# A change to a kernel

A Trainium2 kernel in Tile. Each change is traced through the code before it is run; then its result is given, and at the end why.

## The inputs

From the reference program:

~~~python
D_MODEL = 1024
BATCH = 1
SEQ = 256
DEPTH = 2
D_FF = 2816
FFN_RESIDUAL = 0.5
SSD_HEADS = 16
SSD_HEAD_DIM = 64
D_SSM = SSD_HEADS * SSD_HEAD_DIM
SSD_GROUPS = 2
D_STATE = 128
CONV_WIDTH = 4
CHUNK = 128
CONV_CH = D_SSM + 2 * SSD_GROUPS * D_STATE
POOL_WINDOWS = (2, 4, 8, 16)
POOL_GROUP = 256
D_POOL = POOL_GROUP * len(POOL_WINDOWS)
IN_PROJ = D_SSM + CONV_CH + SSD_HEADS + D_POOL
D_MIX_EVEN = D_SSM + D_POOL
ATTN_HEADS = 16
ATTN_KV_HEADS = 4
ATTN_GROUP = ATTN_HEADS // ATTN_KV_HEADS
ATTN_HEAD_DIM = 64
WINDOW = 128
BLOCK = 128
QKV_DIM = (ATTN_HEADS + 2 * ATTN_KV_HEADS) * ATTN_HEAD_DIM
MEM_LEN = 256
MEM_HEADS = 4
MEM_HEAD_DIM = D_MODEL // MEM_HEADS
EPS = 1e-6
N_EVEN = (DEPTH + 1) // 2
N_ODD = DEPTH // 2
kernel_name = "hybrid_ssd_pool_swa_macaron_trunk"
~~~

The reference program's inputs, by name, type and shape:

~~~text
x: float32 [1, 256, 1024]
mem: float32 [1, 256, 1024]
mem_norm: float32 [1024]
mem_wkv: float32 [1024, 2048]
mem_knorm: float32 [256]
ffn1_norm: float32 [2, 1024]
ffn1_wi: float32 [2, 1024, 5632]
ffn1_wo: float32 [2, 2816, 1024]
mix_norm: float32 [2, 1024]
ssd_in_proj: float32 [1, 1024, 3600]
ssd_conv_w: float32 [1, 4, 1536]
ssd_conv_b: float32 [1, 1536]
ssd_dt_bias: float32 [1, 16]
ssd_a_log: float32 [1, 16]
ssd_d: float32 [1, 16]
ssd_norm: float32 [1, 1024]
pool_w: float32 [1, 4, 256, 256]
pool_scale: float32 [1, 1024]
even_out_proj: float32 [1, 2048, 1024]
attn_wqkv: float32 [1, 1024, 1536]
attn_bqkv: float32 [1, 1536]
attn_qnorm: float32 [1, 64]
attn_knorm: float32 [1, 64]
attn_sinks: float32 [1, 16]
attn_wo: float32 [1, 1024, 1024]
attn_bo: float32 [1, 1024]
xattn_norm: float32 [2, 1024]
xattn_wq: float32 [2, 1024, 1024]
xattn_qnorm: float32 [2, 256]
xattn_wo: float32 [2, 1024, 1024]
ffn2_norm: float32 [2, 1024]
ffn2_wi: float32 [2, 1024, 5632]
ffn2_wo: float32 [2, 2816, 1024]
~~~

## The kernel

This version passes the check below. Parts that the changes do not touch are left out, as marked.

~~~python
import math
from contextlib import ExitStack
import concourse.bass as bass
import concourse.tile as tile
from concourse import mybir
from concourse._compat import with_exitstack
F32 = mybir.dt.float32
F32R = mybir.dt.float32r
I32 = mybir.dt.int32
AF = mybir.ActivationFunctionType
ALU = mybir.AluOpType
AX = mybir.AxisListType
PSUM = bass.MemoryType.PSUM
P = 128
D = 1024
NT = 256
KT = 8
DFF = 2816
NFF = 22
EPS = 1e-6
# ... lines 21 to 37 stand in the diff
def constant_columns(np):
    c = np.zeros((P, C_END), np.float32)
    i = np.arange(P)
    c[:, C_TRI:C_TRI + P] = i[:, None] <= i[None, :]
# ... lines 42 to 49 left out
class Trunk:
# ... lines 51 to 54 left out
        self.rawp = pool("raw", 3)
        self.wp = pool("wsplit", 5)
        self.xp = pool("resid", 1)
        self.sp = pool("small", 2)
        self.mm = pool("mm", 4, space=PSUM)
        self.aux = pool("aux", 4, space=PSUM)
    def bank(self, name="mmb"):
        return self.mm.tile([P, 512], F32, tag="mm", name=name)
    def abank(self, name="auxb"):
        return self.aux.tile([P, 512], F32, tag="aux", name=name)
    def load(self, src, a, b):
        raw = self.rawp.tile([P, a, b], F32, tag="raw", name="raw")
        self.nc.sync.dma_start(out=raw, in_=src)
        return raw
    def split(self, raw, a, b):
        nc = self.nc
        hi = self.wp.tile([P, a, b], F32R, tag="whi", name="whi")
        lo = self.wp.tile([P, a, b], F32R, tag="wlo", name="wlo")
        nc.scalar.copy(hi, raw)
# ... lines 74 to 80 stand in the diff
    def load_chunk(self, by_part=False):
# ... lines 82 to 93 stand in the diff
        def get(k, c, n=P):
            hi, lo = units[k // step]
            return hi[:, k % step, c:c + n], lo[:, k % step, c:c + n]
        self.ready.append(get)
        parts = [lambda u=u: part(u) for u in range(0, ka, step)]
        return (loads, parts) if by_part else parts
    def take(self):
        while self.started < min(self.taken + 2, len(self.chunks)):
            self.start_chunk()
        self.taken += 1
        return self.ready[self.taken - 1]
    def defer(self, key, fn, i=None, plus=0):
        lag = LAGS[key] if i is None else LAGS[key][i]
        self.tasks.append((self.now + lag + plus, fn))
    def tick(self, n=1):
# ... lines 109 to 118 stand in the diff
        due = sorted((t for t in self.tasks if which(t[0])), key=lambda t: t[0])
        self.tasks = [t for t in self.tasks if not which(t[0])]
        for _, fn in due:
            fn()
        self.in_task = False
    def flush(self):
        while self.tasks:
            first = min(t[0] for t in self.tasks)
            self.run_tasks(lambda due: due == first)
    def mm3(self, ps, w, x, start, stop, then=None):
        mm = self.nc.tensor.matmul
        (wh, wl), (xh, xl) = w, x
        mm(ps, lhsT=wh, rhs=xh, start=start, stop=False, skip_group_check=True)
        mm(ps, lhsT=wh, rhs=xl, start=False, stop=False, skip_group_check=True)
        mm(ps, lhsT=wl, rhs=xh, start=False, stop=stop, skip_group_check=True)
# ... lines 134 to 139 stand in the diff
        order = ([(g, k) for k in range(KT) for g in groups] if late
                 else [(g, k) for g in groups for k in range(KT)])
        for (ps, get, c, first), k in order:
            self.mm3(ps, get(k, c), self.hk(k), first and k == 0, k == 7,
                     then if k == 7 and ps is groups[-1][0] else None)
    def rsqrt(self, v, n, y=None, scale=1.0):
# ... lines 146 to 164 left out
    def rstd(self, acc, n, pool, tag, name='', then=None, wide=True):
        nc = self.nc
        r = self.sp.tile([P, 2], F32, tag="rcol", name="rcol")
        rb = pool.tile([P, NT], F32, tag=tag, name="rb", bufs=2) if wide else None
        dg = self.sp.tile([P, 2, P], F32, tag="diag", name="diag", bufs=1) if wide else None
# ... lines 170 to 176 left out
            v = self.sp.tile([P, 2], F32, tag="var", name="var")
# ... lines 178 to 187 left out
        def spread():
            bc = self.abank("rbc")
            for b in range(2):
                nc.tensor.matmul(bc[:, b * P:(b + 1) * P], lhsT=self.ones, rhs=dg[:, b, :],
                                 start=True, stop=True)
            nc.scalar.copy(rb, bc[:, :NT])
            if then:
                then()
# ... lines 196 to 201 left out
    def square_into(self, acc, src, first):
        nc = self.nc
        if first:
            nc.scalar.activation(acc, src, AF.Square)
            return
# ... lines 207 to 275 stand in the diff
            dma = (nc.gpsimd if gi else nc.scalar).dma_start
            at = 0
            for name, n in group:
                self.ofs[name] = (gi, at)
                if name == "bq":
                    dma(out=rows[at:at + n, :], in_=a["attn_bqkv"][0, :D].rearrange("(r c) -> r c", c=P))
# ... lines 282 to 284 left out
                else:
# ... lines 286 to 288 left out
                    src = (v.rearrange("l (r c) -> (l r) c", c=P) if len(v.shape) == 2
                           else v.rearrange("(r c) -> r c", c=P))
                    dma(out=rows[at:at + n, :], in_=src)
                at += n
            cols = cp.tile([P, at], F32, name=f"cols{gi}")
            self.cols.append(cols)
            if gi:
# ... lines 296 to 302 stand in the diff
        self.dist = cst[:, C_DIST:C_DIST + 2 * P]
        self.cnt = cst[:, C_CNT:C_CNT + 64].rearrange("p (k t) -> p k t", t=16)
        self.blk = cst[:, C_BLK:C_BLK + 2]
    def turn(self, cols, rows, n):
        ps = self.abank("colT")
        self.nc.tensor.transpose(ps[:, :n], rows[:n, :], self.idn[:n, :n])
        self.nc.vector.tensor_copy(cols, ps[:, :n])
# ... lines 310 to 446 stand in the diff
        dtb = sml("dtb", [P, 2, 16])
        expa = sml("expa", [P, 2, 16])
        for c in range(2):
            nc.scalar.dma_start(out=dtb[:, c, :], in_=a["ssd_dt_bias"].to_broadcast([P, 16]))
            nc.scalar.dma_start(out=expa[:, c, :], in_=a["ssd_a_log"].to_broadcast([P, 16]))
# ... lines 452 to 455 left out
        st = self.ssd = {}
        bc = sml("bc", [P, 4, NT])
# ... lines 458 to 492 left out
            c = ep.tile([P, NT], F32, tag="cc", name="cc", bufs=3)
# ... lines 494 to 519 left out
        w, ps = self.take(), self.abank("dt")[:, :NT]
        self.project([(ps, w, 0, True)], then=lambda: nc.scalar.copy(d16, ps[:16]))
# ... lines 522 to 526 left out
    def mixer(self, gain, es_steps, after):
        nc, a = self.nc, self.a
        with ExitStack() as es:
            ap = es.enter_context(self.tc.tile_pool(name="mix", bufs=1, reuse_waits="tile"))
            zp = es.enter_context(self.tc.tile_pool(name="mixz", bufs=2, reuse_waits="tile"))
            hs = es.enter_context(ExitStack())
            hp = hs.enter_context(self.tc.tile_pool(name="heads", bufs=1, reuse_waits="tile"))
            y = ap.tile([P, 8, NT], F32, name="y")
            xsn = hp.tile([P, 2, D], F32, name="xsn")
            p_hi8, p_lo8 = (ap.tile([P, 8, NT], F32R, name=n) for n in ("p_hi8", "p_lo8"))
# ... lines 537 to 545 left out
            def turn(j):
                ps = self.abank("xsN")
                for t in range(2):
                    for c in range(2):
                        nc.tensor.transpose(ps[:, c * 256 + t * P:c * 256 + (t + 1) * P],
                                            y[:, 2 * j + t, c * P:(c + 1) * P], self.idn)
                nc.scalar.copy(xsn[:, :, 256 * j:256 * j + 256], ps.rearrange("p (c n) -> p c n", c=2))
# ... lines 553 to 583 left out
            tp = ts.enter_context(self.tc.tile_pool(name="mixt", bufs=2, reuse_waits="tile"))
# ... lines 585 to 621 left out
            for f in range(8):
                if f == 6:
# ... lines 624 to 626 left out
                    kp = es.enter_context(self.tc.tile_pool(name="yn", bufs=1, reuse_waits="tile"))
                    y_hi, y_lo = (kp.tile([P, 8, NT], F32R, name=n) for n in ("y_hi", "y_lo"))
# ... lines 629 to 633 left out
                nc.scalar.activation(z, ps, AF.Silu)
                nc.vector.tensor_tensor(out=y[:, f, :], in0=y[:, f, :], in1=z, op=ALU.mult)
                if f % 4 == 0:
                    gacc = zp.tile([P, NT], F32, tag="gacc", name="gacc")
                self.square_into(gacc, y[:, f, :], f % 4 == 0)
                if f % 4 == 3:
# ... lines 640 to 657 stand in the diff
            self.plan(w_in[:, c:c + 256], KT, 256, 4)
        self.plan(pool_w.rearrange("g k c -> (g k) c"), 8, 256, 4)
        for c in [2576 + 256 * j for j in range(4)] + [256 * j for j in range(4)]:
# ... lines 661 to 684 stand in the diff
        for c in range(2):
            nc.tensor.transpose(ps[:, 16 * c:16 * c + 16], d16[:, c * P:(c + 1) * P], self.idn[:16, :16])
        v, e, s, s2, dt = (sml(n, [P, 2, 16]) for n in ("v", "e", "s", "s2", "dt"))
        V = nc.vector
        V.tensor_tensor(out=v, in0=ps[:, :32].rearrange("p (c h) -> p c h", c=2), in1=dtb, op=ALU.add)
# ... lines 690 to 704 left out
    def decays(self, adt, sml):
        nc, V = self.nc, self.nc.vector
        ps = self.abank("acs")
# ... lines 708 to 718 left out
        V.tensor_tensor(out=at_lo, in0=pt[:16, :NT], in1=at_hi.bitcast(F32), op=ALU.subtract)
        return acs, off, at_hi, at_lo
    def put(self, hi, lo, ps, g):
        nc = self.nc
        nc.scalar.activation(hi, ps, AF.Identity, scale=g)
# ... lines 724 to 730 stand in the diff
        sq = mp.tile([P, D], F32, name="msq")
        ss = mp.tile([P, 2], F32, name="mss")
        for b in range(2):
            nc.scalar.activation(sq, raw[:, b, :], AF.Square, accum_out=ss[:, b:b + 1])
        nc.vector.tensor_scalar(out=ss, in0=ss, scalar1=1.0 / D, scalar2=EPS, op0=ALU.mult, op1=ALU.add)
# ... lines 736 to 739 left out
        def turn(m):
            ps = self.abank("memT")
            for b in range(2):
                nc.tensor.transpose(ps[:, b * P:(b + 1) * P], raw[:, b, m * P:(m + 1) * P], self.idn)
            self.put(self.t_hi[:, m, :], self.t_lo[:, m, :], ps[:, :NT], self.col("mem_norm", m))
# ... lines 745 to 759 left out
        for src, hi, lo in ((self.mk, self.mk_hi, self.mk_lo), (self.mv, self.mv_hi, self.mv_lo)):
# ... lines 761 to 765 left out
    def memory(self, kp, steps):
# ... lines 767 to 770 left out
        with ExitStack() as es:
            tp = es.enter_context(self.tc.tile_pool(name="memt", bufs=2, reuse_waits="tile"))
# ... lines 773 to 788 left out
                ks = tp.tile([P, 4], F32, tag="ks", name="ks")
                junk = tp.tile([P, 256], F32, tag="junk", name="junk")
                kn = tp.tile([P, 2, 512], F32, tag="kn", name="kn")
# ... lines 792 to 803 left out
                def turn(c, kn):
                    for q in range(4):
                        ps = self.abank("kT")
                        for b in range(2):
                            nc.tensor.transpose(ps[:, b * P:(b + 1) * P], kn[:, b, q * P:(q + 1) * P], self.idn)
                        f = 4 * c + q
                        nc.scalar.activation(self.mk[:, f, :], ps[:, :NT], AF.Identity,
                                             scale=self.col("mem_knorm", f % 2))
                self.defer('kT', lambda c=c, kn=kn: turn(c, kn))
    def token_mm(self, ps, w, ks, k0, t_hi, t_lo, b):
        tok = slice(b * P, (b + 1) * P)
        for k in range(*ks):
            f = k0 + k
            wh, wl = w(k, 0, 512)
# ... lines 818 to 821 left out
    def xattn(self, layer, gain):
        nc, a = self.nc, self.a
        with ExitStack() as es:
            ap = es.enter_context(self.tc.tile_pool(name="xat", bufs=1, reuse_waits="tile"))
            tp = es.enter_context(self.tc.tile_pool(name="xatt", bufs=2, reuse_waits="tile"))
            k_hi, k_lo = (ap.tile([P, KT, NT], F32R, name=n) for n in ("o_hi", "o_lo"))
# ... lines 828 to 830 left out
            st = {}
            def factors():
                nc.vector.scalar_tensor_tensor(out=r2, in0=self.R, scalar=1.0 / 256, in1=self.R,
# ... lines 834 to 841 stand in the diff
                nc.vector.tensor_tensor(out=sq[:, 0, :], in0=sq[:, 0, :], in1=sq[:, 1, :], op=ALU.add)
                for e in range(2):
                    self.put(q_hi[:, e, :], q_lo[:, e, :], bank[:, e * NT:(e + 1) * NT],
                             self.col("xattn_qnorm", 2 * layer + e))
                st["q", hd] = q_hi, q_lo, sq
            def qnorm(hd):
# ... lines 848 to 858 left out
            def scores(hd):
                q_hi, q_lo, _ = st.pop(("q", hd))
# ... lines 861 to 895 left out
            def output(hd):
                p_hi, p_lo = st.pop(("pt", hd))
                o = self.abank("oT")
                for e in range(2):
                    cc = slice(hd * 256 + e * P, hd * 256 + (e + 1) * P)
# ... lines 901 to 904 left out
                oh, ol = k_hi[:, 2 * hd:2 * hd + 2, :], k_lo[:, 2 * hd:2 * hd + 2, :]
                nc.scalar.copy(oh, o3)
                nc.vector.tensor_tensor(out=ol, in0=o3, in1=oh.bitcast(F32), op=ALU.subtract)
            for hd in range(4):
# ... lines 909 to 934 stand in the diff
            ap = es.enter_context(self.tc.tile_pool(name="att", bufs=1, reuse_waits="tile"))
            tp = es.enter_context(self.tc.tile_pool(name="attt", bufs=2, reuse_waits="tile"))
            k_hi, k_lo = (ap.tile([P, KT, NT], F32R, name=n) for n in ("ao_hi", "ao_lo"))
# ... lines 938 to 940 left out
                nc.gpsimd.tensor_scalar(out=ab[:, h, :], in0=self.dist, scalar1=-SLOPES[h], scalar2=None,
                                        op0=ALU.mult)
            kes = es.enter_context(ExitStack())
# ... lines 944 to 949 stand in the diff
            nc.vector.tensor_tensor(out=gg, in0=self.col("attn_qnorm"), in1=self.col("attn_knorm"), op=ALU.mult)
            vn = ap.tile([P, 2, NT], F32, name="vn")
            kn = kp.tile([P, 2, NT], F32, name="kn")
            kd = kp.tile([P, 2, 4, 2, 64], F32, name="kd")
            kt = ap.tile([P, 4, NT], F32, name="kt")
            st = {}
            def turn_keys():
# ... lines 957 to 965 left out
                st["sp"] = es.enter_context(self.tc.tile_pool(name="atts", bufs=3, reuse_waits="tile"))
            def keys_values():
                ss = ap.tile([P, 8], F32, name="ss")
# ... lines 969 to 987 left out
            def query(f, bank):
                g, i = f // 2, f % 2
                if i == 0:
                    st["qt", g] = tp.tile([P, 2, NT], F32, tag="qt", name="qt", bufs=3)
                qt = st["qt", g][:, i, :]
                nc.vector.tensor_tensor(out=qt, in0=bank, in1=self.RB, op=ALU.mult)
                sq = tp.tile([P, NT], F32, tag="asq", name="asq", bufs=3)
                nc.scalar.activation(sq, qt, AF.Square, bias=self.col("bq", f))
                nc.scalar.activation(qt, qt, AF.Identity, bias=self.col("bq", f))
                st["sq", f] = sq
# ... lines 998 to 1056 left out
            def turn(g, n):
                s = st["s", g][0]
                pt = self.abank("pT")
                for q in range(3):
                    nc.tensor.transpose(pt[:, q * P:(q + 1) * P], s[:, n, q * P:(q + 1) * P], self.idn)
                p = tp.tile([P, 384], F32, tag="pT", name="pT", bufs=3)
                nc.scalar.copy(p, pt[:, :384])
                st["p", g, n] = p
            def output(g, n):
# ... lines 1066 to 1073 left out
                if hf == 1:
                    f = 2 * g + n // 2
                    nc.scalar.copy(k_hi[:, f, :], o[:, :NT])
                    nc.vector.tensor_tensor(out=k_lo[:, f, :], in0=o[:, :NT], in1=k_hi[:, f, :].bitcast(F32),
                                            op=ALU.subtract)
            blocks = ((0, 0, P), (1, P, 384))
            wk = [self.take(), self.take()]
            banks = [self.bank(), self.bank()]
# ... lines 1082 to 1088 stand in the diff
                for key, fn in (("a_exps", exps), ("a_weights", weights)):
                    self.defer(key, lambda fn=fn, g=g: fn(g), g)
                for n in range(4):
                    self.defer("a_scores", lambda g=g, n=n: scores(g, n), 4 * g + n)
                    self.defer("a_turn", lambda g=g, n=n: turn(g, n), 4 * g + n)
                    self.defer("a_out", lambda g=g, n=n: output(g, n), 4 * g + n)
            for f in range(8):
                if f % 2 == 0:
                    w = self.take()
# ... lines 1098 to 1104 stand in the diff
        for g in range(4):
            self.plan(wqkv[:, g * 256:(g + 1) * 256], KT, 256, 4)
        for f0 in range(0, KT, 2):
            self.plan(wo[f0 * P:(f0 + 2) * P, :], 2, D, 1)
    def run(self):
        a = self.a
        self.chunks, self.ready, self.started, self.taken = [], [], 0, 0
        self.tasks, self.now, self.count, self.in_task, self.waiting = [], 0, 0, False, None
        self.other_side = "right" if self.tc.default_side == "left" else "left"
        self.plan_ffn(a["ffn1_wi"][0], a["ffn1_wo"][0])
        self.plan_memory(a["mem_wkv"], a["ssd_in_proj"][0])
        self.plan_mixer(a["ssd_in_proj"][0], a["pool_w"][0], a["even_out_proj"][0])
        self.plan_xattn(a["xattn_wq"][0], a["xattn_wo"][0])
        self.plan_ffn(a["ffn2_wi"][0], a["ffn2_wo"][0])
# ... lines 1119 to 1125 stand in the diff
        self.setup()
        g = lambda n, l=0, pre=False: (n, l, pre)
        with ExitStack() as kv:
            with self.tc.tile_pool(name="memf", bufs=1, reuse_waits="tile") as fp, ExitStack() as es:
                with self.tc.tile_pool(name="memin", bufs=1, reuse_waits="tile") as mp:
                    self.ffn(g("mix_norm", 0, True), lambda: self.memory_input(mp))
                    ep = es.enter_context(self.tc.tile_pool(name="steps", bufs=1, reuse_waits="tile",
                                                            side=self.other_side))
                    self.memory(fp, lambda: self.mixer_steps(ep))
                self.mixer(g("xattn_norm"), es, lambda: self.memory_split(kv.enter_context(
                    self.tc.tile_pool(name="memkv", bufs=1, reuse_waits="tile", side=self.other_side))))
# ... lines 1137 to 1158 left out
    data = {n: _np.ascontiguousarray(inputs[n]) for n in _INS}
# ... lines 1160 to 1170 left out
~~~

## The check

Each version is built for the chip and then run in the instruction-level simulator with its race detector on. The run must end, and the outputs must be finite and agree with the reference within bounds. A version can fail by a data race, a semaphore race, a deadlock, NaN or inf, wrong values, a read of memory that it has not written, or a refusal by the build. The simulator fills memory that was never written with NaN and refuses most reads of bytes that still belong to an earlier tile. Tile gives a tile its slot at its first write; tiles of one tag take their slots in the order in which the code first writes them, while other ready work may be reordered; a deadlock over slots is found when the kernel is built.

## Change 1, to the kernel above

~~~diff
--- before.py
+++ after.py
@@ -21,17 +21,17 @@
 SLOPES = [2.0 ** (-8.0 * (h + 1) / 16) for h in range(16)]
 FAR = 1e32
 LAGS = {
-    "sums": 6, "spread": 10, "first_keep": 2, "first_sums": 3, "first_spread": 7, "memT": 16, "kT": 12,
+    "gT": 3, "hT": [2, 1.5], "mT": 3.5, "memT": 16, "kT": 12,
     "steps": 2, "decays": 14, "seg": [19, 21, 23, 24, 26, 49, 52, 54],
     "weigh": [25, 26, 27, 29, 31, 51, 57, 59], "cbt": 8, "pool": 9, "group_sums": 6, "group_spread": 15,
-    "last": 2, "keys": 6, "xsT": [9, 13, 17, 20], "heads": [13, 16, 19, 22, 29, 34, 40, 46],
-    "x_norm": [8, 11, 15, 17], "x_scores": [11, 12, 16, 20], "x_weights": [12, 12, 16, 22],
-    "x_turn": [15, 17, 20, 24], "x_out": [16, 20, 22, 26], "qnorm": [4, 6, 7, 10, 12, 14, 15, 18],
+    "keys": 6, "xsT": [9, 13, 17, 20], "heads": [13, 16, 19, 22, 29, 34, 40, 46],
+    "x_norm": [10, 11, 15, 17], "x_scores": [12, 13, 16, 20], "x_weights": [13, 14, 17, 22],
+    "x_turn": [15, 17, 20, 24], "x_out": [17, 20, 22, 26], "qnorm": [4, 6, 7, 10, 12, 14, 15, 18],
     "a_scores": [7, 7, 7, 7, 11, 11, 11, 11, 14, 14, 14, 15, 18, 18, 18, 18],
     "a_weights": [10, 14, 18, 22],
     "a_turn": [12, 12, 12, 12, 16, 16, 17, 17, 19, 19, 20, 20, 25, 25, 26, 26],
     "a_out": [14, 14, 15, 16, 18, 18, 19, 19, 20, 22, 23, 23, 26, 26, 27, 27], "a_exps": [9, 13, 17, 21],
-    "x_sums": 6, "a_sums": 4, "a_spread": 8, "m_sums": 4, "m_spread": 7,
+    "a_spread": 3,
 }
 WARM = 11
 C_TRI, C_DIST, C_CNT, C_BLK, C_END = 0, 128, 384, 448, 450
@@ -74,7 +74,7 @@
         nc.vector.tensor_tensor(out=lo, in0=raw, in1=hi.bitcast(F32), op=ALU.subtract)
         return hi, lo
     def plan(self, src, ka, cols, step):
-        self.chunks.append((src, ka, cols, step))
+        self.chunks.append((src if isinstance(src, list) else [src], ka, cols, step))
     def start_chunk(self):
         for part in self.load_chunk():
             part()
@@ -82,12 +82,17 @@
         src, ka, cols, step = self.chunks[self.started]
         self.started += 1
         raw = self.rawp.tile([P, ka, cols], F32, tag="raw", name="raw")
-        src = src.rearrange("(k p) c -> p k c", p=P)
+        def load(k):
+            at = 0
+            for s in src:
+                n = s.shape[1]
+                self.nc.sync.dma_start(out=raw[:, k, at:at + n],
+                                       in_=s.rearrange("(k p) c -> p k c", p=P)[:, k, :])
+                at += n
         if by_part:
-            loads = [lambda k=slice(u, min(u + step, ka)): self.nc.sync.dma_start(
-                out=raw[:, k, :], in_=src[:, k, :]) for u in range(0, ka, step)]
+            loads = [lambda k=slice(u, min(u + step, ka)): load(k) for u in range(0, ka, step)]
         else:
-            self.nc.sync.dma_start(out=raw, in_=src)
+            load(slice(0, ka))
         units = {}
         def part(u):
             units[u // step] = self.split(raw[:, u:min(u + step, ka), :], min(step, ka - u), cols)
@@ -109,10 +114,7 @@
         if self.in_task:
             return
         self.count += n
-        if self.count < 4:
-            return
-        self.count -= 4
-        self.now += 1
+        self.now = self.count / 4
         self.run_tasks(lambda due: due <= self.now)
     def run_tasks(self, which):
         self.in_task = True
@@ -134,6 +136,13 @@
         if then:
             then()
         self.tick()
+    def tok3(self, ps, x, w, start, stop):
+        mm = self.nc.tensor.matmul
+        (xh, xl), (wh, wl) = x, w
+        mm(ps, lhsT=xh, rhs=wh, start=start, stop=False)
+        mm(ps, lhsT=xl, rhs=wh, start=False, stop=False)
+        mm(ps, lhsT=xh, rhs=wl, start=False, stop=stop)
+        self.tick(2)
     def hk(self, k):
         return self.h_hi[:, k, :], self.h_lo[:, k, :]
     def project(self, groups, late=False, then=None):
@@ -207,69 +216,101 @@
         sq = self.sp.tile([P, NT], F32, tag="sq", name="sq")
         nc.scalar.activation(sq, src, AF.Square)
         nc.vector.tensor_tensor(out=acc, in0=acc, in1=sq, op=ALU.add)
-    def x_ready(self, m, gain):
-        nc = self.nc
-        if gain is None:
-            return
-        xm = self.x[:, m, :]
-        if m == 0:
-            self.acc = self.sp.tile([P, NT], F32, tag="acc", name="acc")
+    def add_rows(self, ps, b, c, scale=None):
+        xs = self.x[:, b, c * 512:(c + 1) * 512]
+        if scale is None:
+            self.nc.vector.tensor_tensor(out=xs, in0=ps, in1=xs, op=ALU.add)
+        else:
+            self.nc.vector.scalar_tensor_tensor(out=xs, in0=ps, scalar=scale, in1=xs,
+                                                op0=ALU.mult, op1=ALU.add)
+        self.square(b, c)
+    def square(self, b, c):
+        if (b, c) == (0, 0):
+            self.ss = self.sp.tile([P, 2, 2], F32, tag="ss", name="ss")
+        junk = self.sp.tile([P, 512], F32, tag="junk", name="junk")
+        self.nc.scalar.activation(junk, self.x[:, b, c * 512:(c + 1) * 512], AF.Square,
+                                  accum_out=self.ss[:, b, c:c + 1])
+    def half_ready(self, c, gain):
         if gain[2]:
-            self.square_into(self.acc, xm, m == 0)
-            if m == KT - 1:
+            if c == 1:
+                self.token_rstd()
                 self.normalised(gain)
             return
-        g = self.col(gain[0], 8 * gain[1] + m)
-        nc.scalar.activation(self.h_hi[:, m, :], xm, AF.Identity, scale=g)
-        nc.vector.scalar_tensor_tensor(out=self.h_lo[:, m, :], in0=xm, scalar=g,
-                                       in1=self.h_hi[:, m, :].bitcast(F32), op0=ALU.mult, op1=ALU.subtract)
-        self.square_into(self.acc, xm, m == 0)
-        if m == KT - 1:
-            name = {"xattn_norm": "x_", "mix_norm": "a_"}.get(gain[0], "")
-            self.block_rstd(self.acc, name, gain[0] != "xattn_norm")
-    def block_rstd(self, acc, name="", wide=True):
+        for k in range(4):
+            self.turn_in(self.x, 4 * c + k, gain, LAGS["hT"][c] + k)
+        if c == 1:
+            self.token_rstd()
+            if gain[0] == "mix_norm":
+                self.spread_rstd()
+    def turn_in(self, src, k, gain, lag):
+        st = []
+        g = self.col(gain[0], 8 * gain[1] + k)
+        def turn(b):
+            if b == 0:
+                st.append(self.abank("hT"))
+            ps = st[0][:, :NT]
+            self.nc.tensor.transpose(ps[:, b * P:(b + 1) * P], src[:, b, k * P:(k + 1) * P], self.idn)
+            if b == 1:
+                self.put(self.h_hi[:, k, :], self.h_lo[:, k, :], ps, g)
+        for b in range(2):
+            self.tasks.append((self.now + lag + b / 2, lambda b=b: turn(b)))
+    def token_rstd(self):
+        nc = self.nc
+        self.R = self.sp.tile([P, 2], F32, tag="rcol", name="rcol")
+        v = self.sp.tile([P, 2], F32, tag="var", name="var")
+        nc.vector.tensor_tensor(out=v, in0=self.ss[:, :, 0], in1=self.ss[:, :, 1], op=ALU.add)
+        nc.vector.tensor_scalar(out=v, in0=v, scalar1=1.0 / D, scalar2=EPS, op0=ALU.mult, op1=ALU.add)
+        self.rsqrt(v, 2, self.R)
+    def spread_rstd(self):
+        nc = self.nc
         self.waiting = []
-        def done():
+        self.RB = self.sp.tile([P, NT], F32, tag="rbx", name="rb", bufs=1)
+        dg = self.sp.tile([P, 2, P], F32, tag="diag", name="diag", bufs=1)
+        for b in range(2):
+            nc.vector.tensor_scalar(out=dg[:, b, :], in0=self.idn, scalar1=self.R[:, b:b + 1],
+                                    scalar2=None, op0=ALU.mult)
+        def spread():
+            bc = self.abank("rbc")
+            for b in range(2):
+                nc.tensor.matmul(bc[:, b * P:(b + 1) * P], lhsT=self.ones, rhs=dg[:, b, :],
+                                 start=True, stop=True)
+            nc.scalar.copy(self.RB, bc[:, :NT])
             fns, self.waiting = self.waiting, None
             for fn in fns:
                 fn()
-        self.R, self.RB = self.rstd(acc, D, self.sp, "rbx", name, done, wide)
+        self.defer("a_spread", spread)
     def normed(self, fn):
         if self.waiting is None:
             fn()
         else:
             self.waiting.append(fn)
     def normalised(self, gain):
-        nc = self.nc
-        def scale():
-            for m in range(KT):
-                t = self.sp.tile([P, NT], F32, tag="xn", name="xn", bufs=3)
-                nc.vector.scalar_tensor_tensor(out=t, in0=self.x[:, m, :],
-                                               scalar=self.col(gain[0], 8 * gain[1] + m), in1=rb,
-                                               op0=ALU.mult, op1=ALU.mult)
-                nc.scalar.copy(self.h_hi[:, m, :], t)
-                nc.vector.tensor_tensor(out=self.h_lo[:, m, :], in0=t, in1=self.h_hi[:, m, :].bitcast(F32),
-                                        op=ALU.subtract)
-        _, rb = self.rstd(self.acc, D, self.sp, "rbx", "m_", scale)
+        xs = self.memp.tile([P, 2, D], F32, name="xs")
+        for c in range(2):
+            for b in range(2):
+                cc = slice(c * 512, (c + 1) * 512)
+                self.nc.vector.tensor_scalar(out=xs[:, b, cc], in0=self.x[:, b, cc], scalar1=self.R[:, b:b + 1],
+                                             scalar2=None, op0=ALU.mult)
+        for k in range(KT):
+            self.turn_in(xs, k, gain, LAGS["mT"] + k)
     def setup(self):
         nc, a, cp = self.nc, self.a, self.cp
         self.idn = cp.tile([P, P], F32, name="idn")
         nc.sync.dma_start(out=self.idn, in_=a["ident"])
-        xn = self.rawp.tile([P, 2, D], F32, tag="raw", name="xn")
+        self.x = self.xp.tile([P, 2, D], F32, name="x")
         for b in range(2):
-            nc.sync.dma_start(out=xn[:, b, :], in_=a["x"][0, b * P:(b + 1) * P, :])
+            nc.sync.dma_start(out=self.x[:, b, :], in_=a["x"][0, b * P:(b + 1) * P, :])
         self.ones = cp.tile([P, P], F32, name="ones")
         nc.vector.memset(self.ones, 1.0)
         idle = self.bank("idle")
         for _ in range(WARM):
             nc.tensor.matmul(idle[:, :P], lhsT=self.ones, rhs=self.ones, start=True, stop=True)
-        self.x = self.xp.tile([P, KT, NT], F32, name="x")
         self.h_hi = self.xp.tile([P, KT, NT], F32R, name="h_hi")
         self.h_lo = self.xp.tile([P, KT, NT], F32R, name="h_lo")
         self.ofs, self.cols, self.late_cols = {}, [], []
         groups = [[("ffn1_norm", 16)],
                   [("mix_norm", 16), ("xattn_norm", 16), ("ffn2_norm", 16), ("mem_norm", 8), ("ssd_norm", 8),
-                   ("pool_scale", 8), ("attn_bo", 8), ("ssd_conv_b", 12), ("mem_knorm", 2), ("xattn_qnorm", 4)],
+                   ("pool_scale", 8), ("ssd_conv_b", 12), ("mem_knorm", 2), ("xattn_qnorm", 4)],
                   [("ssd_conv_w", 48), ("bq", 8), ("attn_qnorm", 1), ("attn_knorm", 1)]]
         for gi, group in enumerate(groups):
             rows = cp.tile([P, P], F32, name=f"rows{gi}")
@@ -296,7 +337,7 @@
                 self.late_cols.append((cols, rows, at))
                 continue
             self.turn(cols, rows, at)
-            self.first_input(xn)
+            self.first_input()
         cst = cp.tile([P, C_END], F32, name="cst")
         nc.gpsimd.dma_start(out=cst, in_=a["consts"])
         self.tri = cst[:, C_TRI:C_TRI + P]
@@ -310,137 +351,109 @@
     def col(self, name, i=0):
         gi, at = self.ofs[name]
         return self.cols[gi][:, at + i:at + i + 1]
-    def first_input(self, xn):
-        nc = self.nc
-        banks = []
+    def first_input(self):
         loads, parts = zip(*(self.load_chunk(True) for _ in range(2)))
-        for u in range(2):
-            for load in loads:
+        for load in loads:
+            for u in range(2):
                 load[u]()
         for q in range(4):
             ps = self.abank("xT")
-            banks.append(ps)
             for t in range(2):
                 m = 2 * q + t
                 for b in range(2):
-                    nc.tensor.transpose(ps[:, t * NT + b * P:t * NT + (b + 1) * P],
-                                        xn[:, b, m * P:(m + 1) * P], self.idn)
+                    self.nc.tensor.transpose(ps[:, t * NT + b * P:t * NT + (b + 1) * P],
+                                             self.x[:, b, m * P:(m + 1) * P], self.idn)
             for t in range(2):
                 m = 2 * q + t
-                src, g = ps[:, t * NT:(t + 1) * NT], self.col("ffn1_norm", m)
-                nc.scalar.activation(self.h_hi[:, m, :], src, AF.Identity, scale=g)
-                nc.vector.scalar_tensor_tensor(out=self.h_lo[:, m, :], in0=src, scalar=g,
-                                               in1=self.h_hi[:, m, :].bitcast(F32),
-                                               op0=ALU.mult, op1=ALU.subtract)
-            if q < 2:
-                parts[q][0]()
-        for p in parts:
-            p[1]()
-        acc = self.sp.tile([P, 2], F32, tag="acc0", name="acc0", bufs=1)
+                self.put(self.h_hi[:, m, :], self.h_lo[:, m, :], ps[:, t * NT:(t + 1) * NT],
+                         self.col("ffn1_norm", m))
+            parts[q // 2][q % 2]()
         for b in range(2):
-            nc.scalar.activation(xn[:, b, :], xn[:, b, :], AF.Square, accum_out=acc[:, b:b + 1])
-        def keep():
-            for q in range(4):
-                (nc.vector.tensor_copy if q % 2 else nc.scalar.copy)(
-                    self.x[:, 2 * q:2 * q + 2, :], banks[q].rearrange("p (t n) -> p t n", t=2))
-        self.defer("first_keep", keep)
-        self.block_rstd(acc, "first_")
-    def plan_ffn(self, wi, wo, last=False):
-        for j in range(NFF // 2):
-            self.plan(wi[:, j * 256:(j + 1) * 256], KT, 256, 4)
-            self.plan(wi[:, DFF + j * 256:DFF + (j + 1) * 256], KT, 256, 4)
-        if last:
             for c in range(2):
-                for k0 in range(0, NFF, 4):
-                    kn = min(4, NFF - k0)
-                    self.plan(wo[k0 * P:(k0 + kn) * P, c * 512:(c + 1) * 512], kn, 512, 2)
-            return
-        for mp in range(4):
-            for k0, kn in ((0, 8), (8, 8), (16, 6)):
-                self.plan(wo[k0 * P:(k0 + kn) * P, mp * 256:(mp + 1) * 256], kn, 256, 4)
+                self.square(b, c)
+        self.token_rstd()
+    def plan_ffn(self, wi, wo):
+        for j in range(5):
+            for t in (0, DFF):
+                for k0 in (0, 4):
+                    self.plan(wi[k0 * P:(k0 + 4) * P, t + j * 512:t + (j + 1) * 512], 4, 512, 2)
+        for k0 in (0, 4):
+            rows = wi[k0 * P:(k0 + 4) * P, :]
+            self.plan([rows[:, 2560:DFF], rows[:, DFF + 2560:]], 4, 512, 2)
+        for c in range(2):
+            for k0 in range(0, NFF, 4):
+                kn = min(4, NFF - k0)
+                self.plan(wo[k0 * P:(k0 + kn) * P, c * 512:(c + 1) * 512], kn, 512, 2)
     def ffn(self, gain, early=None):
         nc = self.nc
         with ExitStack() as es:
             ap = es.enter_context(self.tc.tile_pool(name="ffn", bufs=1, reuse_waits="tile"))
-            tp = es.enter_context(self.tc.tile_pool(name="ffnt", bufs=2, reuse_waits="tile"))
+            tp = es.enter_context(self.tc.tile_pool(name="ffnt", bufs=4, reuse_waits="tile"))
             a_hi = ap.tile([P, NFF, NT], F32R, name="a_hi")
             a_lo = ap.tile([P, NFF, NT], F32R, name="a_lo")
-            def evac(f, bank):
-                gu = tp.tile([P, 2, NT], F32, tag="gu", name="gu")
-                nc.vector.tensor_tensor(out=gu, in0=bank.rearrange("p (a n) -> p a n", a=2),
-                                        in1=self.RB[:, None, :].to_broadcast([P, 2, NT]), op=ALU.mult)
-                s = tp.tile([P, NT], F32, tag="s", name="s")
-                nc.scalar.activation(s, gu[:, 0, :], AF.Silu)
-                nc.vector.tensor_tensor(out=s, in0=s, in1=gu[:, 1, :], op=ALU.mult)
-                nc.scalar.copy(a_hi[:, f, :], s)
-                nc.vector.tensor_tensor(out=a_lo[:, f, :], in0=s, in1=a_hi[:, f, :].bitcast(F32),
-                                        op=ALU.subtract)
-            for j in range(NFF // 2):
-                g, u = self.take(), self.take()
+            def columns():
                 banks = [self.bank(), self.bank()]
-                grp = [[(banks[t][:, :NT], g, t * P, True), (banks[t][:, NT:], u, t * P, False)]
-                       for t in range(2)]
-                if j == 0:
-                    self.project(grp[0] + grp[1], late=True)
-                for t in range(2):
-                    if j:
-                        self.project(grp[t])
-                    self.normed(lambda f=2 * j + t, bank=banks[t]: evac(f, bank))
-                if j == 2:
+                for k0 in (0, 4):
+                    self.rows_mm(banks, self.take(), 4, k0, self.hk, KT)
+                return banks
+            def turn(s, f, i, b, st):
+                if (i, b) == (0, 0):
+                    st.append(self.abank("gT"))
+                ps = st[0]
+                nc.tensor.transpose(ps[:, i * NT + b * P:i * NT + (b + 1) * P],
+                                    s[b][:, (f + i) % 4 * P:((f + i) % 4 + 1) * P], self.idn)
+                if (i, b) == (1, 1):
+                    p3 = ps.rearrange("p (i n) -> p i n", i=2)
+                    nc.scalar.copy(a_hi[:, f:f + 2, :], p3)
+                    nc.vector.tensor_tensor(out=a_lo[:, f:f + 2, :], in0=p3,
+                                            in1=a_hi[:, f:f + 2, :].bitcast(F32), op=ALU.subtract)
+            for j in range(6):
+                n = 512 if j < 5 else 256
+                s = [tp.tile([P, 512], F32, tag="s", name="s") for _ in range(2)]
+                gate = columns()
+                for b in range(2):
+                    nc.scalar.activation(s[b][:, :n], gate[b][:, :n], AF.Silu, scale=self.R[:, b:b + 1])
+                up = columns() if j < 5 else gate
+                for b in range(2):
+                    nc.vector.scalar_tensor_tensor(out=s[b][:, :n], in0=up[b][:, 512 - n:],
+                                                   scalar=self.R[:, b:b + 1], in1=s[b][:, :n],
+                                                   op0=ALU.mult, op1=ALU.mult)
+                for p in range(n // 256):
+                    st = []
+                    for b in range(2):
+                        for i in range(2):
+                            self.tasks.append((self.now + LAGS["gT"] + 2 * p + b + i / 2,
+                                               lambda f=4 * j + 2 * p, i=i, b=b, s=s, st=st: turn(s, f, i, b, st)))
+                if j == 1:
                     while self.late_cols:
                         self.turn(*self.late_cols.pop())
-                if j == 4 and early:
+                if j == 2 and early:
                     early()
-            if gain is None:
-                return self.ffn_last(a_hi, a_lo, tp)
-            for mp in range(4):
+            for c in range(2):
                 banks = [self.bank(), self.bank()]
-                for k0, kn in ((0, 8), (8, 8), (16, 6)):
-                    w = self.take()
-                    for u in range(0, kn, 4):
-                        for t in range(2):
-                            for k in range(u, min(u + 4, kn)):
-                                f = k0 + k
-                                self.mm3(banks[t][:, :NT], w(k, t * P), (a_hi[:, f, :], a_lo[:, f, :]),
-                                         f == 0, f == NFF - 1)
-                for t in range(2):
-                    m = 2 * mp + t
-                    nc.vector.scalar_tensor_tensor(out=self.x[:, m, :], in0=banks[t][:, :NT], scalar=0.5,
-                                                   in1=self.x[:, m, :], op0=ALU.mult, op1=ALU.add)
-                    self.x_ready(m, gain)
-    def ffn_last(self, a_hi, a_lo, tp):
-        nc = self.nc
-        xn = tp.tile([P, 2, D], F32, tag="xn", name="xn", bufs=1)
-        def turn(b, q):
-            ps = self.abank("xN")
-            for m in range(4):
-                nc.tensor.transpose(ps[:, m * P:(m + 1) * P],
-                                    self.x[:, q * 4 + m, b * P:(b + 1) * P], self.idn)
-            nc.scalar.copy(xn[:, b, q * 512:(q + 1) * 512], ps)
-        for i in range(4):
-            self.defer('last', lambda i=i: turn(i % 2, i // 2), plus=2 * i)
-        for c in range(2):
-            banks = [self.bank(), self.bank()]
-            for k0 in range(0, NFF, 4):
-                kn = min(4, NFF - k0)
-                w = self.take()
-                for u in range(0, kn, 2):
-                    for b in range(2):
-                        for k in range(u, u + 2):
-                            f = k0 + k
-                            tok = slice(b * P, (b + 1) * P)
-                            wh, wl = w(k, 0, 512)
-                            for i, (l, r) in enumerate(((a_hi, wh), (a_lo, wh), (a_hi, wl))):
-                                nc.tensor.matmul(banks[b], lhsT=l[:, f, tok], rhs=r,
-                                                 start=f == 0 and i == 0, stop=f == NFF - 1 and i == 2)
-                            self.tick(2)
+                for k0 in range(0, NFF, 4):
+                    self.rows_mm(banks, self.take(), min(4, NFF - k0), k0,
+                                 lambda f: (a_hi[:, f, :], a_lo[:, f, :]), NFF)
+                for b in range(2):
+                    if gain is None:
+                        self.rows_out(tp, banks[b], b, c)
+                    else:
+                        self.add_rows(banks[b], b, c, 0.5)
+                if gain:
+                    self.half_ready(c, gain)
+    def rows_mm(self, banks, w, kn, k0, kk, last):
+        for k in range(kn):
+            xh, xl = kk(k0 + k)
             for b in range(2):
-                o = tp.tile([P, 512], F32, tag="o", name="o")
-                for u in (0, 256):
-                    cc = slice(c * 512 + u, c * 512 + u + 256)
-                    nc.vector.scalar_tensor_tensor(out=o[:, u:u + 256], in0=banks[b][:, u:u + 256], scalar=0.5,
-                                                   in1=xn[:, b, cc], op0=ALU.mult, op1=ALU.add)
-                    nc.sync.dma_start(out=self.a["out"][0, b * P:(b + 1) * P, cc], in_=o[:, u:u + 256])
+                tok = slice(b * P, (b + 1) * P)
+                self.tok3(banks[b], (xh[:, tok], xl[:, tok]), w(k, 0, 512), k0 + k == 0, k0 + k == last - 1)
+    def rows_out(self, tp, ps, b, c):
+        o = tp.tile([P, 512], F32, tag="o", name="o")
+        for u in (0, 256):
+            cc = slice(c * 512 + u, c * 512 + u + 256)
+            self.nc.vector.scalar_tensor_tensor(out=o[:, u:u + 256], in0=ps[:, u:u + 256], scalar=0.5,
+                                                in1=self.x[:, b, cc], op0=ALU.mult, op1=ALU.add)
+            self.nc.sync.dma_start(out=self.a["out"][0, b * P:(b + 1) * P, cc], in_=o[:, u:u + 256])
     def mixer_steps(self, ep):
         nc, a = self.nc, self.a
         sml = lambda n, s, dt=F32: ep.tile(s, dt, name=n)
@@ -640,18 +653,20 @@
                     rbg.append(self.rstd(gacc, 512, zp, "rbg", "group_",
                                          then=lambda f=f: norm(f - 3, f + 1, rbg[f // 4]))[1])
             after()
-            banks = [self.bank() for _ in range(4)]
+            banks = [[self.bank(), self.bank()] for _ in range(2)]
             for f0 in range(0, 8, 2):
-                self.k_outer(banks, self.take(), [(k, f0 + k) for k in range(2)],
-                             lambda f: (p_hi8[:, f, :], p_lo8[:, f, :]), f0 == 0)
-            for mt in range(4):
-                w = self.take()
-                for u in (0, 4):
-                    for t in range(2):
-                        for k in range(u, u + 4):
-                            self.mm3(banks[mt][:, t * NT:(t + 1) * NT], w(k, t * P),
-                                     (y_hi[:, k, :], y_lo[:, k, :]), False, k == 7)
-                self.add_pair(banks[mt], mt, gain)
+                self.k_outer(banks, self.take(), f0, lambda f: (p_hi8[:, f, :], p_lo8[:, f, :]), f0 == 0)
+            for c in range(2):
+                for k0 in (0, 4):
+                    w = self.take()
+                    for k in range(4):
+                        for b in range(2):
+                            tok = slice(b * P, (b + 1) * P)
+                            self.tok3(banks[c][b], (y_hi[:, k0 + k, tok], y_lo[:, k0 + k, tok]), w(k, 0, 512),
+                                      False, k0 + k == 7)
+                for b in range(2):
+                    self.add_rows(banks[c][b], b, c)
+                self.half_ready(c, gain)
     def plan_mixer(self, w_in, pool_w, w_out):
         cols = [1024 + 256 * j for j in range(4)]
         for c in cols:
@@ -661,24 +676,16 @@
             self.plan(w_in[:, c:c + 256], KT, 256, 4)
         for f0 in range(0, 8, 2):
             self.plan(w_out[(8 + f0) * P:(10 + f0) * P, :], 2, D, 1)
-        for mt in range(4):
-            self.plan(w_out[:KT * P, mt * 256:mt * 256 + 256], KT, 256, 4)
-    def k_outer(self, banks, w, ks, kk, first):
-        for k, f in ks:
-            for m in range(KT):
-                self.mm3(banks[m // 2][:, (m % 2) * NT:(m % 2 + 1) * NT], w(k, m * P), kk(f),
-                         first and k == 0 and m % 2 == 0, False)
-    def add_pair(self, bank, mp, gain, bias=None):
-        nc = self.nc
-        for t in range(2):
-            m = 2 * mp + t
-            ps, xm = bank[:, t * NT:(t + 1) * NT], self.x[:, m, :]
-            if bias is None:
-                nc.vector.tensor_tensor(out=xm, in0=ps, in1=xm, op=ALU.add)
-            else:
-                nc.vector.scalar_tensor_tensor(out=xm, in0=ps, scalar=self.col(bias, m), in1=xm,
-                                               op0=ALU.add, op1=ALU.add)
-            self.x_ready(m, gain)
+        for c in range(2):
+            for k0 in (0, 4):
+                self.plan(w_out[k0 * P:(k0 + 4) * P, c * 512:(c + 1) * 512], 4, 512, 2)
+    def k_outer(self, banks, w, f0, kk, first):
+        for k in range(2):
+            xh, xl = kk(f0 + k)
+            for b in range(2):
+                tok = slice(b * P, (b + 1) * P)
+                for c in range(2):
+                    self.tok3(banks[c][b], (xh[:, tok], xl[:, tok]), w(k, c * 512, 512), first and k == 0, False)
     def steps(self, d16, dtb, expa, sml):
         nc = self.nc
         ps = self.abank("dtT")
@@ -724,7 +731,7 @@
         nc.vector.scalar_tensor_tensor(out=lo, in0=ps, scalar=g, in1=hi.bitcast(F32),
                                        op0=ALU.mult, op1=ALU.subtract)
     def memory_input(self, mp):
-        nc = self.nc
+        nc, self.memp = self.nc, mp
         raw = mp.tile([P, 2, D], F32, name="mraw")
         nc.sync.dma_start(out=raw, in_=self.a["mem"].rearrange("o (b p) d -> p (o b) d", p=P))
         self.t_hi, self.t_lo = (mp.tile([P, KT, NT], F32R, name=n) for n in ("t_hi", "t_lo"))
@@ -834,8 +841,6 @@
                                                op0=ALU.mult, op1=ALU.mult)
                 nc.vector.tensor_scalar(out=r16, in0=self.R, scalar1=1.0 / 16, scalar2=None, op0=ALU.mult)
             def query(hd, bank):
-                if hd == 0:
-                    self.normed(factors)
                 q_hi, q_lo = (tp.tile([P, 2, NT], F32R, tag=n, name=n) for n in ("q_hi", "q_lo"))
                 sq = tp.tile([P, 2, NT], F32, tag="qsq", name="qsq")
                 nc.scalar.activation(sq, bank.rearrange("p (e n) -> p e n", e=2), AF.Square)
@@ -909,26 +914,33 @@
                 for key, fn in (("x_norm", qnorm), ("x_scores", scores), ("x_weights", weights),
                                 ("x_turn", turn), ("x_out", output)):
                     self.defer(key, lambda fn=fn, hd=hd: fn(hd), hd)
-            for hd in range(4):
+            factors()
+            ws, qb = [self.take(), self.take()], [self.bank(), self.bank()]
+            self.project([(qb[h][:, e * NT:(e + 1) * NT], ws[h], e * P, e == 0) for h in range(2) for e in range(2)],
+                         True, lambda: [query(h, qb[h]) for h in range(2)])
+            for hd in range(2, 4):
                 w, bank = self.take(), self.bank()
                 self.project([(bank[:, :NT], w, 0, True), (bank[:, NT:], w, P, False)],
-                             hd == 0, lambda hd=hd, bank=bank: query(hd, bank))
+                             False, lambda hd=hd, bank=bank: query(hd, bank))
             self.out_rows(lambda f: (k_hi[:, f, :], k_lo[:, f, :]), gain)
     def plan_xattn(self, wq, wo):
         for hd in range(4):
             self.plan(wq[:, hd * 256:(hd + 1) * 256], KT, 256, 4)
         for f0 in range(0, KT, 2):
             self.plan(wo[f0 * P:(f0 + 2) * P, :], 2, D, 1)
-    def out_rows(self, kk, gain, bias=None):
-        banks = [self.bank() for _ in range(4)]
+    def out_rows(self, kk, gain):
+        banks = [[self.bank(), self.bank()] for _ in range(2)]
         for f0 in (0, 2, 4):
-            self.k_outer(banks, self.take(), [(k, f0 + k) for k in range(2)], kk, f0 == 0)
+            self.k_outer(banks, self.take(), f0, kk, f0 == 0)
         w = self.take()
-        for m in range(KT):
-            for k in range(2):
-                self.mm3(banks[m // 2][:, m % 2 * NT:(m % 2 + 1) * NT], w(k, m * P), kk(6 + k), False, k == 1)
-            if m % 2 == 1:
-                self.add_pair(banks[m // 2], m // 2, gain, bias)
+        for c in range(2):
+            for b in range(2):
+                tok = slice(b * P, (b + 1) * P)
+                for k in range(2):
+                    xh, xl = kk(6 + k)
+                    self.tok3(banks[c][b], (xh[:, tok], xl[:, tok]), w(k, c * 512, 512), False, k == 1)
+                self.add_rows(banks[c][b], b, c)
+            self.half_ready(c, gain)
     def attention(self, gain):
         nc, a = self.nc, self.a
         with ExitStack() as es:
@@ -944,6 +956,8 @@
             kp = kes.enter_context(self.tc.tile_pool(name="attk", bufs=1, reuse_waits="tile"))
             bkv = kp.tile([P, 512], F32, name="bkv")
             nc.scalar.dma_start(out=bkv, in_=a["attn_bqkv"][:, 1024:1536].to_broadcast([P, 512]))
+            bo = kp.tile([P, D], F32, name="bo")
+            nc.scalar.dma_start(out=bo, in_=a["attn_bo"].to_broadcast([P, D]))
             snk = ap.tile([P, 16], F32, name="snk")
             nc.scalar.dma_start(out=snk, in_=a["attn_sinks"].to_broadcast([P, 16]))
             gg = ap.tile([P, 1], F32, name="gg")
@@ -1082,7 +1096,9 @@
             for k in range(KT):
                 for b in range(2):
                     self.token_mm(banks[b], wk[k // 4], (k % 4, k % 4 + 1), k // 4 * 4, self.h_hi, self.h_lo, b)
-            self.normed(keys_values)
+            keys_values()
+            for b in range(2):
+                nc.gpsimd.tensor_tensor(out=self.x[:, b, :], in0=self.x[:, b, :], in1=bo, op=ALU.add)
             for f in range(8):
                 self.defer("qnorm", lambda f=f: query_norm(f), f)
             for g in range(4):
@@ -1098,7 +1114,7 @@
                 ps = self.bank()[:, :NT]
                 self.project([(ps, w, f % 2 * P, True)], False,
                              lambda f=f, ps=ps: self.normed(lambda: query(f, ps)))
-            self.out_rows(lambda f: (k_hi[:, f, :], k_lo[:, f, :]), gain, "attn_bo")
+            self.out_rows(lambda f: (k_hi[:, f, :], k_lo[:, f, :]), gain)
     def plan_attention(self, wqkv, wo):
         for q in range(2):
             self.plan(wqkv[q * 512:(q + 1) * 512, 1024:1536], 4, 512, 2)
@@ -1119,7 +1135,7 @@
         self.plan_ffn(a["ffn1_wi"][1], a["ffn1_wo"][1])
         self.plan_attention(a["attn_wqkv"][0], a["attn_wo"][0])
         self.plan_xattn(a["xattn_wq"][1], a["xattn_wo"][1])
-        self.plan_ffn(a["ffn2_wi"][1], a["ffn2_wo"][1], True)
+        self.plan_ffn(a["ffn2_wi"][1], a["ffn2_wo"][1])
         with self.tc.manual_schedule(engines={mybir.EngineType.PE}):
             self.blocks()
     def blocks(self):
~~~

### Trace

1. The hunks, in order:
 - LAGS: drops most of the sums/spread keys, first_keep and last, adds gT, hT, mT, and moves a_spread, x_norm, x_scores, x_weights and x_out. `x_out[0]` goes from 16 to 17.
 - plan/load_chunk: a source may be a list, written side by side into one raw tile.
 - tick: `now` becomes `count / 4`, a fraction.
 - tok3: token-major products, `tick(2)`.
 - x_ready/block_rstd give way to add_rows, square, half_ready, turn_in, token_rstd, spread_rstd (tags ss, junk, rcol, var, rbx, diag; aux banks).
 - normalised: tile xs in the memory-input pool.
 - setup/first_input: x is `[P, 2, D]`; attn_bo leaves the columns.
 - ffn: 512-wide chunks, tag s with 4 slots, transposes into a_hi/a_lo; rows_mm, rows_out.
 - mixer tail, k_outer, out_rows: banks[c][b].
 - memory_input: stores memp.
 - xattn: factors first, two heads projected together.
 - attention: bo is added to x on GpSimd; keys_values runs at once.
 - run: plan_ffn loses its flag.

2. Chunks. Is the list source placed correctly? For j=5 the sources are `rows[:, 2560:DFF]` (256 columns) and `rows[:, DFF+2560:]` (256), landing at 0:256 and 256:512 of raw. The gate reads `[:n]` with n=256, and up reads `up[b][:, 512 - n:]`, which is 256:512. Each chunk has 4 rows of 512 in steps of 2, so 2 units of 4 KiB, the size used before. `parts[q // 2][q % 2]` splits chunk 0 then chunk 1. The bytes match.

3. Slots of wsplit (5). columns() takes one chunk, emits its products, then takes the next. At the second take, chunks 0, 1 and 2 want 6 units; the sixth waits for unit 0, whose PE readers are already emitted. In xattn two takes come before the products, but the four units needed first are already ahead in tag order. No cycle there.

4. ffn turns. One columns() is 2·4·2 tok3 at half a unit, so 8 units. For j=0, turns come at +3, +3.5, +4, +4.5 (p=0) and +5 to +6.5 (p=1), inside the next gate. Tag s has 4 slots, two per j; j=2's first write waits for j=0's transposes, emitted long before. For j=5, f=20 turns at +3 to +4.5, and the down product reaches f=20 after 20 units. `(f+i)%4` is 0 and 1 there, within the 256 written columns. Bank and column `i*NT + b*P` fill 512 floats, one bank. This place holds.

5. Accumulation. out_rows opens banks[c][b] with start at f0=0, k=0, one group per 2 KiB bank with full 512 columns, and stops at k==1 of the last weights. The four banks equal the four mm slots. In the xattn projection, e=0 carries `first` and e=1 does not; with `late`, e=0 at k=0 comes first in each bank, so the PSUM page's rule in the Trainium skill (clear once, later columns overwrite where the bit is clear) is met.

6. GpSimd adds bo to x, both in SBUF, so the operands are legal. The attention out_rows then adds the product. The earlier turns read x before the add in code order, or after it if emitted later. c=1 turns of the preceding ffn end at +5, while 16 token_mm calls come before the add; their ticks are in left-out lines.

7. PE order. `manual_schedule(engines={PE})` keeps PE in the order of emission, so a deferred task must be emitted before the matmul that reads its result. Does x_out keep that? In xattn all tasks are deferred at now=N, directly before `factors()`. Then: `project` with 4 groups × 8 k = 32 mm3, one tick each, 8 units; heads 2 and 3 give 2×16 = 32 ticks, 8 units. No other tick stands between, since ticks inside tasks return at once. Hence `out_rows` begins at N+16.

8. At N+16 the due tasks are those with lag ≤ 16. Head 0: norm 10, scores 12, weights 13, turn 15 are emitted; output is 17 and is not. `out_rows` then calls `k_outer(banks, take, 0, kk, True)`, whose first tok3 has `lhsT=xh` from `k_hi[:, 0, :]`. take() emits no task, and neither out_rows nor k_outer calls flush. The count reaches 17 only after two tok3 calls on f=0.

9. Who writes `k_hi[:, 0, :]` before that? The tile is `o_hi`, fresh from pool "xat". The printed writer is output(hd): `oh = k_hi[:, 2*hd:2*hd+2, :]`, `nc.scalar.copy(oh, o3)`, and for f=0 that is output(0). Heads 1 to 3 run at 20, 22 and 26. So the first two products, (b=0,c=0) and (b=0,c=1), name a tile nothing has yet written. Tile derives read-after-write only from earlier code, so no wait can mend this.

10. Does the arithmetic agree with the old constants? Old x_out was [16, 20, 22, 26] against readers at 16, 20, 24 and 28: each fits, the first two exactly. Attention's a_out for g=0 ends at 16, again exactly the start of its out_rows. The new k_outer costs 8 tok3 × 0.5 = 4 units as before, so the later readers stand at 20, 24 and 28. Only 17 against 16 breaks the pattern.

11. A second place: turn_in after out_rows. half_ready(0) at T0 sets k=0 at T0+2 and T0+2.5; c=1 takes 4 tok3, 2 units. The put for k=0 is thus emitted at T1+0.5, while a following block's first product reads h k=0 at T1. That would use old h values, finite but wrong, unless left-out lines of the block sequence flush. The mixer tail spends 8 units on c=1, so the first xattn gets its h: k=4 at T1+2 against a reader at T1+4.

12. Weighing: the chunk layout, the slots and the ffn turns hold. The stale h comes later and would be wrong values. The earlier fault is certain on every schedule, because PE order is fixed: in the first cross-attention the output projection reads o_hi/o_lo for f=0 before any write to the tile. The forecast is a refused or NaN-yielding read of unwritten memory, met as a never-written read.

Verdict before the run: it reads memory that it has not written, or goes out of bounds (chance of passing: 6 in 100).

### Result

The version read memory that it had not written, or went out of bounds.

~~~text
RuntimeError: Attempt to read data for sbuf tensor o_hi_3924 (id: 523) accessed memory that's potentially conflicting with
  - mk_1587 (line 776, id: 230)
~~~

## Trying a fix

Steps 8 and 9 found it: `o_hi_3924` (id 523) is read before `output(0)` writes it, over bytes of `mk_1587` (line 776, id 230). `x_out[0]` must be 16. Step 11's slip is mended too: `hT[0]` must be 1.5, placing the first `put` at T1.

~~~diff
--- before.py
+++ after.py
@@ -22,10 +22,10 @@
 FAR = 1e32
 LAGS = {
-    "gT": 3, "hT": [2, 1.5], "mT": 3.5, "memT": 16, "kT": 12,
+    "gT": 3, "hT": [1.5, 1.5], "mT": 3.5, "memT": 16, "kT": 12,
     "steps": 2, "decays": 14, "seg": [19, 21, 23, 24, 26, 49, 52, 54],
     "weigh": [25, 26, 27, 29, 31, 51, 57, 59], "cbt": 8, "pool": 9, "group_sums": 6, "group_spread": 15,
     "keys": 6, "xsT": [9, 13, 17, 20], "heads": [13, 16, 19, 22, 29, 34, 40, 46],
     "x_norm": [10, 11, 15, 17], "x_scores": [12, 13, 16, 20], "x_weights": [13, 14, 17, 22],
-    "x_turn": [15, 17, 20, 24], "x_out": [17, 20, 22, 26], "qnorm": [4, 6, 7, 10, 12, 14, 15, 18],
+    "x_turn": [15, 17, 20, 24], "x_out": [16, 20, 22, 26], "qnorm": [4, 6, 7, 10, 12, 14, 15, 18],
     "a_scores": [7, 7, 7, 7, 11, 11, 11, 11, 14, 14, 14, 15, 18, 18, 18, 18],
     "a_weights": [10, 14, 18, 22],
~~~

`output(0)` is now emitted in the tick that reaches N+16, before `out_rows`, and after its turn at 15. After `out_rows`, `put` for row k below 4 comes at T1+k, exactly when the next block reads it. No tile grows; at most two `hT` banks are open together. The remaining risk is wrong values from left-out lines, chiefly `mixer_steps` reading h before the `mT` turns end at T1+11. Chance of passing: 77 in 100.

The patched version passed the check.

The pass confirms that the order cures the fault; the patched version was not run on a chip. "must" is too strong twice: `x_out[0]` may be at most 16 and must come no earlier than its turn, due at 15, and `hT[0]` may be at most 1.5. The `hT` hunk was not run alone, and whether left-out block lines flush is not shown, so it is not proven needed. Of the change only the move of `x_out[0]` from 16 to 17 is taken back; the `hT` turns for c = 0 come half a unit earlier.

## Why change 1 failed

The code's rule decides the case: deferred work is emitted by tick count, and PE keeps emission order, so a task that produces an operand must come due no later than its first reader. Before the change the first head's output was due at N+16, the very unit at which `out_rows` began, so its margin was zero.

A chip would be harmed too: the code emits the product ahead of the write it needs, so PE would multiply leftover bytes (not run).

The trace in hindsight. Steps 7 to 9 decided it, and their counts hold.

Step 11's second fault, stale h after `out_rows`, recounts for k = 0 to 3: each put falls half a unit after the first reader of row k if no flush stands between the blocks. It rests on the left-out block sequence, and the failing run does not reach it. The patched version moves those puts to T1+k, the unit of the reader, and passes, which does not show that the old lag would have failed.

Step 6 left the `bo` add open on left-out ticks. The failing run does not settle it; the patched version keeps those lines and passes.

To carry over. When lags of deferred tasks or the ticks per product change, count ticks from the defer to the first instruction that reads each task's result; the lag, whose unit is four ticks, must not exceed a quarter of that count unless a flush emits the task before that reader.
